# A change to a kernel

A Trainium2 kernel in raw Bass. Each change is traced through the code before it is run; then its result is given, and at the end why.

## The inputs

From the reference program:

~~~python
D_MODEL = 1024
BATCH = 1
SEQ = 256
DEPTH = 1
CTX_LEN = 256
GRID_W = 64
A_HEADS = 4
A_DK = 128
A_DV = 128
A_KW = A_HEADS * A_DK
A_VW = A_HEADS * A_DV
A_CHUNK = 64
B_GROUPS = 4
B_GW = 128
B_W = B_GROUPS * B_GW
B_CHUNK = 2 * GRID_W
D_FF = -(-8 * D_MODEL // (3 * 256)) * 256
N_MOD = 6
EPS = 1e-6
CTX_STATE_COLS = 2 * A_KW + A_VW
SPLIT_IDX = (A_KW, 2 * A_KW, 2 * A_KW + A_VW, 3 * A_KW + A_VW, 3 * A_KW + 2 * A_VW,
             3 * A_KW + 2 * A_VW + B_W, 3 * A_KW + 2 * A_VW + 2 * B_W,
             3 * A_KW + 2 * A_VW + 2 * B_W + D_MODEL)
IN_COLS = 3 * A_KW + 2 * A_VW + 2 * B_W + 2 * D_MODEL
DEPTH_2 = 2
GLA_HEADS = 4
GLA_DK = 128
GLA_DV = 256
GLA_GATE_RANK = 16
GLA_GATE_TAU = 16.0
GLA_CHUNK = 64
GLA_PROJ = GLA_HEADS * (2 * GLA_DK + 2 * GLA_DV) + GLA_GATE_RANK
SWA_HEADS = 16
SWA_KV_HEADS = 4
SWA_GROUP = SWA_HEADS // SWA_KV_HEADS
SWA_HEAD_DIM = 64
SWA_WINDOW = 128
SWA_BLOCK = 128
ROT_DIM = SWA_HEAD_DIM // 4
ROPE_THETA = 500000.0
def setup_inputs(seed=0):
    out = dict(first_inputs(seed))
    for name, value in second_inputs(seed + 1).items():
        if name != "x":
            out[name + "_2"] = value
    return out
def setup_inputs(seed=0):
    import zlib
    import numpy as np
    out = dict(_drawn_inputs(seed))
    spreads = {}
    factors = {'ctx': 6.684,
     'c_ctx': 8.0,
     'b_mod': 3.808,
     'g_norm_a': 3.344,
     'ln_v_g': 5.54,
     'ln_v_b': 8.0,
     'b_s': 3.652,
     'norm_g_2': 3.778,
     'gla_b_g2_2': 4.394,
     'gla_norm_g_2': 7.933,
     'kv_mod_b_2': 6.692,
     'kv_norm_g_2': 8.0,
     'swa_sinks_2': 64.0,
     'final_norm_g_2': 8.841}
    for name, (base, spread) in spreads.items():
        noise = np.random.default_rng([zlib.crc32(name.encode()), seed]).standard_normal(out[name].shape)
        drawn = base * np.exp(spread * noise) if base else spread * noise
        out[name] = __import__('jax').numpy.asarray(drawn.astype(out[name].dtype))
    for name, factor in factors.items():
        out[name] = (out[name] * factor).astype(out[name].dtype)
    return out
~~~

## The kernel

This version passes the check below. Parts that the changes do not touch are left out, as marked.

~~~python
from contextlib import ExitStack
import numpy as np
from concourse import bass, mybir
D, T, P, KT = 1024, 256, 128, 8
FF = 2816
FT = FF // P
HEADS, CHUNK, NCH = 4, 64, 4
RING = 4
SLOT = 2048
EXPERTS, PH, TOPK = 16384, 8, 16
EPS = 1e-6
PAIRS = EXPERTS // (2 * P)
# ... lines 13 to 30 left out
        self.sems = sems
# ... lines 32 to 35 left out
    def skip(self, name, n):
        self.seen[name] = self.seen.get(name, 0) + n
    def more(self, name, n=1):
        self.skip(name, n)
        return self.value(name, self.seen[name])
    def refill(self, name):
        self.fills[name] = self.fills.get(name, 0) + 1
        return self.fills[name] > 1
    def freed(self, name):
        return self.value(name, self.fills[name] - 1)
    def stepped(self):
        self.steps += 1
        return self.value("dve_step", self.steps)
# ... lines 49 to 68 left out
def build(nc, a, out):
    f32, u32, i32 = mybir.dt.float32, mybir.dt.uint32, mybir.dt.int32
    ALU, ACT, AX = mybir.AluOpType, mybir.ActivationFunctionType, mybir.AxisListType
    MUL, ADD, SUB = ALU.mult, ALU.add, ALU.subtract
    ctx = ExitStack()
    with ctx:
        def sb(name, shape, dt=f32):
            return ctx.enter_context(nc.sbuf_tensor(name, shape, dt))
        ctx_at = -(-nc.sbuf_base // 32) * 32
        ctxT = sb("ctxT", [P, KT, T])
        h_at = nc.sbuf_base
        H = sb("H", [P, KT, 2 * T])
        ring_at = nc.sbuf_base
        ring = sb("ring", [P, RING, SLOT])
        xT = sb("xT", [P, KT, T])
# ... lines 84 to 97 left out
        lbs = sb("lbs", [P, 2, 8])
        nrm_at = nc.sbuf_base
        nrm = sb("nrm", [P, 2, T])
# ... lines 101 to 106 stand in the diff
            return vec[:, VEC[name][0]:VEC[name][1]]
        def C(name):
# ... lines 109 to 118 left out
        def kt(ap, k=KT):
            return ap.rearrange("p (k t) -> p k t", k=k)
        mod_pair = H[:, :, :].rearrange("p k t -> p (k t)").rearrange("p (s c) -> p s c", s=2)
        hT = H[:, :, :].rearrange("p k t -> p (k t)")[:, 0:KT * T].rearrange("p (k t) -> p k t", k=KT)
        hT2 = H[:, :, :].rearrange("p k t -> p (k t)")[:, KT * T:2 * KT * T].rearrange("p (k t) -> p k t", k=KT)
        Hc, Hx = H[:, :, 0:T], H[:, :, T:2 * T]
        ident, ones, iota = C("ident"), C("ones"), C("iota")
        BK = [ctx.enter_context(nc.psum_tensor(f"bank{i}", [P, 512], f32)) for i in range(8)]
        NAMES = (["consts_in", "x_in", "ctx_in", "mix_in", "sub_in", "wgl_in", "pos_in", "wg2_in", "cact", "act_step", "dve_step",
                  "mod_acc", "mod_quad", "mod_used", "mod_v", "mod_turn", "mod_bank", "proj", "turn", "bank4", "bank5", "sq", "ms", "var", "std", "h",
                  "q_hi", "q_lo", "hi", "split", "lb", "gate", "gates_f", "logf", "expo", "exps", "lin_in",
                  "scores", "masked", "dstate", "state", "o_sum", "o_bank0", "o_bank1", "osq", "oms", "ovar", "ostd", "odiag", "orep",
                  "o_done", "wctx", "s0", "s0_in", "vln", "sgu", "merged", "rows", "y_out", "out_done", "trig",
# ... lines 132 to 138 stand in the diff
        M1 = cut([("fg0", 2048), ("fg1", 2048), ("cum0", 2048), ("cum1", 2048),
# ... lines 140 to 148 left out
        xin_hi = nc.alloc_sbuf_tensor_at("xin_hi", [P, 2, SLOT], f32r, offset=arena_at + 4 * 4096)
# ... lines 150 to 158 left out
        M4 = cut([("kS", 1024), ("vS", 512), ("vP", 2048), ("cosT", 256), ("sinT", 256), ("qS", 2048), ("tR", 512),
# ... lines 160 to 166 left out
        yN = arena[:, 0:2048].rearrange("p (a d) -> p a d", a=2)
# ... lines 168 to 174 left out
        hP = M5["hP"].rearrange("p (k t) -> p k t", k=KT)
# ... lines 176 to 187 left out
        def peer_sections(l):
            queries = [(a["peer_wq"][l], PH, "q_lo", 1)]
# ... lines 190 to 196 stand in the diff
                    + [(a["w_in"], 9, "proj", 2), (a["w_mod"], 2, "mod_acc", 1), (a["w_in"], 5, "proj", 2)]
# ... lines 198 to 211 left out
        for dram, panels, signal, _ in SECTIONS:
# ... lines 213 to 221 left out
        for _, panels, signal, _ in SECTIONS:
# ... lines 223 to 227 left out
        for _, panels, signal, per in SECTIONS:
# ... lines 229 to 259 left out
        def _(sync):
# ... lines 261 to 268 stand in the diff
            def load(src):
                nonlocal n
                if n >= RING:
# ... lines 272 to 277 stand in the diff
                    sync.dma_start(mix_in, a["mix"]).then_inc(sems["mix_in"], 16)
            for dram, panels, signal, per in SECTIONS:
# ... lines 280 to 314 left out
                sync.wait_ge(sems["proj"], total["proj"] + BLOCKS)
# ... lines 316 to 338 left out
        def _(pe):
# ... lines 340 to 342 left out
            def next_panel():
                n = panel[0]
                pe.wait_ge(sems[f"loaded{n % RING}"], e.more(f"loaded{n % RING}", 16))
                panel[0] += 1
                return slot(n)
# ... lines 348 to 353 left out
            def mod_first(panels):
                pe.wait_ge(sems["cact"], e.more("cact"))
                if e.refill("mod_bank"):
                    pe.wait_ge(sems["mod_bank"], e.freed("mod_bank"))
                done = []
                def turned():
                    n = done[-1]
                    pe.wait_ge(sems["mod_row"], len(done))
                    for c in range(2 * n, 2 * n + 2):
                        mm(BK[6][:, 2 * c:2 * c + 2], mod_rows[0:2, c * P:(c + 1) * P], ident[0:2, 0:2], start=True, stop=True)
                def own_turned(x):
                    pe.wait_ge(sems["mod_v"], x + 1)
                    for j in range(2):
                        for s in range(2):
                            c = 2 * (2 * OWN[x] + j) + s
                            last = mm(BK[6][:, c:c + 1], own_sums[:, x, s, j * P:(j + 1) * P], ones[:, 0:1], start=True, stop=True)
                    return last
                for n in range(panels):
                    if n in OWN:
                        e.skip(f"loaded{panel[0] % RING}", 16)
                        panel[0] += 1
                        continue
                    w = next_panel().rearrange("p (k c) -> p k c", k=KT)
                    q = len(done)
                    for k in range(KT):
                        last = mm(BK[q % 4][0:2, 0:2 * P], cact[:, k:k + KT + 1:KT], w[:, k, :], start=(k == 0), stop=(k == KT - 1))
                    last.then_inc(sems["mod_acc"], 1)
                    if q:
                        turned()
# ... lines 383 to 388 stand in the diff
            def mod_between(n):
                for _ in range(n):
                    e.skip(f"loaded{panel[0] % RING}", 16)
                    panel[0] += 1
            def mod_fold(panels):
                if e.refill("mod_bank"):
                    pe.wait_ge(sems["mod_bank"], e.freed("mod_bank"))
                pe.wait_ge(sems["mod_quad"], e.more("mod_quad", panels))
# ... lines 397 to 400 left out
            def turn_over(times):
                name = f"bank{4 + e.tile % 2}"
                if e.fills.get(name):
# ... lines 404 to 417 stand in the diff
                for n in range(panels):
                    w = next_panel().rearrange("p (k c) -> p k c", k=ks)
                    for j in range(tiles):
                        bank = ring_bank()
                        for k in range(ks):
                            if first and n == 0 and j == 0:
                                fresh(k, int(first), name)
                            last = mm(bank[:, 0:width], w[:, k, j * P:(j + 1) * P], rhs(k), start=(k == 0), stop=(k == ks - 1))
                        last.then_inc(sems["proj"], 1)
# ... lines 427 to 433 left out
                        last.then_inc(sems["proj"], 1)
# ... lines 435 to 466 left out
            def lin_out(m, h, dirs, E, vcols, s0):
# ... lines 468 to 482 left out
                for x in range(E):
                    for d in range(dirs):
                        qd = kt(m[f"qd{d}"] if dirs == 2 else m["qi0"], 4)
                        for r in range(NCH):
# ... lines 487 to 493 left out
                            last = mm(o[:, x * T + c * CHUNK:x * T + (c + 1) * CHUNK], st[:, x * P:(x + 1) * P],
                                      qd[:, h, c * CHUNK:(c + 1) * CHUNK], start=False, stop=(r == NCH - 1),
                                      skip_group_check=True)
# ... lines 497 to 513 left out
            def lin_spread(diag):
                pe.wait_ge(sems["odiag"], e.more("odiag"))
                for n in range(8):
# ... lines 517 to 526 stand in the diff
                pe.wait_ge(sems["sub_in"], e.more("sub_in", 16))
                qT = M5["qT"].rearrange("p (s t) -> p s t", s=16)
                sel = M5["sel"].rearrange("p (b r n) -> p b r n", b=2, r=3)
                def rank_bank(n):
                    if e.refill(f"rank_bank{n % 4}"):
                        pe.wait_ge(sems[f"rank_bank{n % 4}"], e.freed(f"rank_bank{n % 4}"))
# ... lines 533 to 558 left out
                    last.then_inc(sems["proj"], 1)
# ... lines 560 to 580 left out
                            last.then_inc(sems["proj"], 1)
# ... lines 582 to 625 left out
                    last.then_inc(sems["rows" if j else "w_free0"], 1)
# ... lines 627 to 638 left out
                    value_rows(j % 2, False, j == 3)
                for r in range(2):
# ... lines 641 to 648 stand in the diff
                proj_cols(1, lambda k: H[:, k, :], 2 * T, first=(2 if n == 0 else 0))
                mod_between(2)
            for _ in range(2):
# ... lines 652 to 667 left out
                        last.then_inc(sems["proj"], 1)
# ... lines 669 to 671 left out
                        pe.wait_ge(sems["xin_hi"], 2 * (p - XF) + 2)
                        if p == XF:
                            pe.wait_ge(sems["x_hi"], 2)
                            pe.wait_ge(sems["x_lo"], 2)
# ... lines 676 to 682 left out
                            pe.wait_ge(sems["xin_lo"], p - XF + 1)
# ... lines 684 to 686 left out
                    last.then_inc(sems["proj"], 1)
# ... lines 688 to 773 left out
                        last.then_inc(sems["proj"], 1)
                pe.wait_ge(sems["up_hi"], 2 * p + 2)
                if p == 0:
                    pe.wait_ge(sems["up_lo"], 1)
# ... lines 778 to 787 left out
                            pe.wait_ge(sems["up_lo"], p + 1)
# ... lines 789 to 795 left out
            def down(n, j, d, a_, b_):
                w = wd_split[:, n % 2, a_, :].rearrange("p (j d) -> p j d", j=2)
                return mm(BK[d // 2][:, d % 2 * T:(d % 2 + 1) * T], w[:, j, d * P:(d + 1) * P], hf_split[:, b_, 2 * n + j, :],
                          start=(n == j == a_ == b_ == 0 and d % 2 == 0), stop=(n == FT // 2 - 1 and j == 1 and a_ == 1),
                          skip_group_check=True)
            for n in range(FT // 2 - 1):
                next_panel()
                pe.wait_ge(sems["hf_lo"], n + 1)
                for j in range(2):
                    pe.wait_ge(sems["wd_hi"], 2 * n + j + 1)
                    for a_, b_ in ((0, 0), (0, 1), (1, 0)):
                        if a_ == 1:
                            pe.wait_ge(sems["wd_lo"], 2 * n + j + 1)
                        for d in range(KT):
                            last = down(n, j, d, a_, b_)
                last.then_inc(sems["rows"], 1)
# ... lines 812 to 814 left out
            pe.wait_ge(sems["hf_lo"], FT // 2)
            pe.wait_ge(sems["wd_hi"], FT)
            pe.wait_ge(sems["wd_lo"], FT)
            for d in range(KT):
                for j in range(2):
                    for a_, b_ in ((0, 0), (0, 1), (1, 0)):
                        last = down(FT // 2 - 1, j, d, a_, b_)
                if d % 2:
                    last.then_inc(sems["down"] if d < 7 else sems["rows"], 1)
# ... lines 824 to 831 stand in the diff
            turn_over(4)
# ... lines 833 to 860 left out
                    last.then_inc(sems["proj"], 1)
# ... lines 862 to 882 left out
            og_tiles(4)
# ... lines 884 to 890 stand in the diff
            def kq_tile(m, h):
                if m % 2 == 0:
                    kq_panel[0] = next_panel().rearrange("p (k c) -> p k c", k=KT)
# ... lines 894 to 898 left out
                last.then_inc(sems["proj"], 1)
            def rot(n, back):
                pe.wait_ge(*e.tile_out(back))
                src = kS[:, n, :] if n < 4 else qS[:, n - 4, :]
# ... lines 903 to 914 left out
                last.then_inc(sems["proj"], 1)
# ... lines 916 to 920 left out
            def att_scores(h):
# ... lines 922 to 927 left out
                    pe.wait_ge(sems["att_sfree"], e.more("att_sfree"))
                mm(b[:, 0:P], q[:, 0:P], kS[r, g, 0:P], start=True, stop=True)
                mm(b[:, P:3 * P], q[:, P:2 * P], kS[r, g, 0:2 * P], start=True, stop=True).then_inc(sems["att_s"], 1)
            def att_out(h):
# ... lines 932 to 934 left out
                if s == 0:
                    if e.refill(f"att_bank{j % 2}"):
                        pe.wait_ge(sems[f"att_bank{j % 2}"], e.freed(f"att_bank{j % 2}"))
                mm(b[:, 0:P], vP[:, 0, g, s, :], pT[:, h % 2, 0:P], start=(s == 0), stop=False, skip_group_check=True)
# ... lines 939 to 944 stand in the diff
                    q_at.append(e.tile)
# ... lines 946 to 950 left out
                    att_scores(2 * (j - 2) + 1)
# ... lines 952 to 975 stand in the diff
                for tt in range(2):
# ... lines 977 to 981 left out
        def _(act):
            e = Counts(sems)
            A = act.activation
            def evac(name, dst, func, width=T, split=None, **kw):
# ... lines 986 to 988 left out
                src = BK[b][:, 0:width]
# ... lines 990 to 1004 stand in the diff
                if shift is not None:
                    for k in range(KT):
                        act.wait_ge(sems["hs"], e.more("hs"))
# ... lines 1008 to 1017 stand in the diff
            def lin_copy(m, h, E):
                oT, osq = kt(m["oT"], 4 * E), kt(m["osq"] if E == 2 else m["tA"], 4 * E)
                act.wait_ge(sems["o_sum"], e.more("o_sum"))
                src = BK[2 + h % 2][:, 0:E * T].rearrange("p (x t) -> p x t", x=E)
                A(oT[:, h * E:(h + 1) * E, :], src, ACT.Copy)
                A(osq[:, h * E:(h + 1) * E, :], src, ACT.Square).then_inc(sems[f"o_bank{h % 2}"], 1)
            def lin_root(stats):
                act.wait_ge(sems["ovar"], e.more("ovar"))
                A(stats, stats, ACT.Sqrt).then_inc(sems["ostd"], 1)
            def peer(l, scale_col, shift):
                def hi_q(h):
                    m = QUERY[l][h]
                    act.wait_ge(sems[f"loaded{m % RING}"], 16 * (m // RING + 1 + (PAIRS * l if m % RING < 2 else 0)))
                    for j in range(2):
                        half = slice(j * D, (j + 1) * D)
                        A(q_split[:, h % 2, 0, half], slot(m)[:, half], ACT.Copy).then_inc(sems["q_hi"], 1)
                if l == 0:
# ... lines 1035 to 1041 stand in the diff
                    A(h_split[:, 0, k, :], hP[:, k, :], ACT.Identity, bias=modc[:, shift + k:shift + k + 1]).then_inc(sems["h"], 1)
                qT = M5["qT"].rearrange("p (s t) -> p s t", s=16)
# ... lines 1044 to 1099 left out
                        act.wait_ge(sems["proj"], done + b - 1)
# ... lines 1101 to 1131 left out
                    act.wait_ge(sems["rows" if b % 2 else "w_free0"], (FT // 2 if b % 2 else 0) + PAIRS * l + 1)
# ... lines 1133 to 1137 left out
                        act.wait_ge(sems["rows" if b % 2 else "w_free0"],
                                    i * 2 + ((FT // 2 if b % 2 else 0) + PAIRS * l + b // 2))
# ... lines 1140 to 1145 left out
            A(lbs[:, 0, :], lbs[:, 0, :], ACT.Sigmoid).then_inc(sems["gate"], 1)
            for src, dst, there in ((ctxT, Hc, "ctx_in"), (xT, Hx, "x_in")):
# ... lines 1148 to 1156 stand in the diff
                    A(dst[:, k, :], dst[:, k, :], ACT.Identity, bias=modc[:, shift + k:shift + k + 1]).then_inc(sems["h"], 1)
            def forgets(d, hs):
                for h in hs:
# ... lines 1160 to 1163 left out
            def ctx_weights(d):
                act.wait_ge(sems["cums"], e.more("cums"))
# ... lines 1166 to 1168 left out
                last.then_inc(sems["wexp"], 1)
# ... lines 1170 to 1223 left out
                    A(xin_hi[:, p % 2, part], slot(m)[:, part], ACT.Copy).then_inc(sems["xin_hi"], 1)
# ... lines 1225 to 1228 left out
                    act.wait_ge(sems["x_free"], 1)
                    for j in range(2):
                        part = slice(4 * j, 4 * j + 4)
                        A(x_split[:, 0, part, :], Hx[:, part, :], ACT.Copy).then_inc(sems["x_hi"], 1)
# ... lines 1233 to 1256 left out
            act.wait_ge(sems["vvar"], e.more("vvar"))
# ... lines 1258 to 1268 left out
            e.tiles("proj", 16)
# ... lines 1270 to 1274 left out
                    A(wd_split[:, p % 2, 0, half], slot(m)[:, half], ACT.Copy).then_inc(sems["up_hi"], 1)
# ... lines 1276 to 1281 left out
                act.wait_ge(sems["hs"], e.more("hs"))
# ... lines 1283 to 1286 left out
                A(hf_split[:, 0, 2 * n:2 * n + 2, :], hf[:, 2 * n:2 * n + 2, :], ACT.Copy).then_inc(sems["hf_hi"], 1)
# ... lines 1288 to 1292 left out
                    A(wd_split[:, n % 2, 0, half], slot(m)[:, half], ACT.Copy).then_inc(sems["wd_hi"], 1)
# ... lines 1294 to 1303 left out
                e.tiles("proj", 2)
                act.wait_ge(sems["proj"], e.seen["proj"])
# ... lines 1306 to 1313 left out
            for n in range(2, FT // 2):
                act.wait_ge(sems["rows"], n - 1)
                hi_down(n)
            e.skip("rows", FT // 2)
            for k in range(KT):
# ... lines 1319 to 1324 stand in the diff
            for k in range(KT):
                act.wait_ge(sems["hs"], e.more("hs"))
                A(hT[:, k, :], hT[:, k, :], ACT.Identity, bias=modc[:, k:k + 1]).then_inc(sems["h"], 1)
# ... lines 1328 to 1330 left out
            A(M3["glT"][0:16, :], BK[evac_gl][0:16, 0:T], ACT.Copy).then_inc(sems[f"bank{evac_gl}"], 1)
# ... lines 1332 to 1348 left out
            A(M3["dec"][:, 0:16].rearrange("p (h c) -> p h c", h=4), chunks(M3["cum0"])[:, :, :, CHUNK - 1], ACT.Exp,
              scale=tau).then_inc(sems["exps"], 1)
# ... lines 1351 to 1377 left out
                    act.wait_ge(sems["hs"], e.more("hs"))
# ... lines 1379 to 1408 left out
                    A(kt(M4["oS"], 8)[:, j, :], BK[2 + j % 2][:, 0:T], ACT.Copy).then_inc(sems[f"att_bank{j % 2}"], 1)
# ... lines 1410 to 1426 left out
            rows = out.rearrange("o (a p) d -> p (o a) d", p=P)
# ... lines 1428 to 1436 left out
        def _(dve):
            e = Counts(sems)
            TT, TS, STT = dve.tensor_tensor, dve.tensor_scalar, dve.scalar_tensor_tensor
            def ring_tile(name):
                b = 4 + e.tile % 2
                e.tile += 1
                dve.wait_ge(sems[name], e.more(name))
# ... lines 1444 to 1450 stand in the diff
                    dve.wait_ge(sems["mod_acc"], q + 1)
                    dve.tensor_copy(mod_rows[0:2, n * 2 * P:(n + 1) * 2 * P], BK[q % 4][0:2, 0:2 * P]).then_inc(sems["mod_row"], 1)
                    copied.append(n)
                def own(x, s):
                    r = panel[0] % RING
                    if s == 0:
                        dve.wait_ge(sems[f"loaded{r}"], e.more(f"loaded{r}", 16))
                    w, acc = ring[:, r, :].rearrange("p (k c) -> p k c", k=KT), own_sums[:, x, s, :]
                    for k in range(KT):
                        col = cact[:, s * KT + k:s * KT + k + 1]
                        if k == 0:
                            ins = TS(acc, w[:, 0, :], col, None, MUL)
                        else:
                            dve.wait_ge(sems["dve_step"], e.stepped())
                            ins = STT(acc, w[:, k, :], col, acc, MUL, ADD)
                        if k < KT - 1:
                            ins.then_inc(sems["dve_step"], 1)
                    if s:
# ... lines 1469 to 1481 stand in the diff
                TT(modc[:, 0:2 * panels], both[:, :, 0], bias, ADD)
                TT(modc[:, 48:48 + 2 * panels], both[:, :, 1], bias, ADD).then_inc(sems["mod_bank"], 1)
                dve.wait_ge(sems["mod_bank"], mod_uses[0] + 1)
                mod_uses[0] += 1
            slots = []
            def mod_between(n, c_col, first=0, last=KT):
                if first == 0:
                    slots.clear()
                    for _ in range(n):
                        r = panel[0] % RING
                        panel[0] += 1
                        dve.wait_ge(sems[f"loaded{r}"], e.more(f"loaded{r}", 16))
                        slots.append(r)
                wrapped = n == 2 and slots[1] < slots[0]
                part = ring[:, 0:RING:RING - 1, :] if wrapped else ring[:, slots[0]:slots[0] + n, :]
                w = part.rearrange("p s (k c) -> p s k c", k=KT)
                acc, turned = macc[:, 0:n, :], (nrm[:, 0:2, :] if n == 2 else macc[:, 1:2, :])
                for k in range(first, last):
                    col = cact[:, c_col + k:c_col + k + 1]
                    ins = TS(acc, w[:, :, 0, :], col, None, MUL) if k == 0 else STT(acc, w[:, :, k, :], col, acc, MUL, ADD)
                    if k < KT - 1:
                        ins.then_inc(sems["dve_step"], 1)
                        dve.wait_ge(sems["dve_step"], e.stepped())
                if last < KT:
                    return
                ins.then_inc(sems["mod_acc"], n)
                mods_done[0] += n
                dve.wait_ge(sems["mod_acc"], mods_done[0])
                dve.transpose(turned.rearrange("p s c -> p (s c)"), acc.rearrange("p s c -> p (s c)")).then_inc(sems["dve_step"], 1)
                dve.wait_ge(sems["dve_step"], e.stepped())
                to = quad[:, summed[0]:summed[0] + n, :, :].rearrange("p n j w -> p n (j w)")
                dve.tensor_reduce(to[:, ::-1, :] if wrapped else to, turned.rearrange("p s (b q) -> p s b q", q=32),
                                  AX.X, ADD).then_inc(sems["mod_quad"], n)
                summed[0] += n
# ... lines 1516 to 1527 left out
            def used(n):
                for _ in range(n):
                    e.skip(f"loaded{panel[0] % RING}", 16)
                    panel[0] += 1
            def make_gain(i, scale, g):
# ... lines 1533 to 1540 stand in the diff
                for k in range(KT):
                    ins = STT(dst[:, k, :], src[:, k, :], g[:, k:k + 1], nrm[:, 0, :], MUL, MUL)
                    if shift:
# ... lines 1544 to 1552 stand in the diff
                dve.wait_ge(*e.tile_out())
            lins = [0, 0]
            def lin(m, dirs, E, root_buf, dv, s0, last_steps, behind=None):
                sc = m["sc"].rearrange("p (b q n) -> p b q n", b=2, q=4)
                oT = kt(m["oT"], 4 * E)
                for h in range(HEADS):
# ... lines 1559 to 1561 left out
                    for d in range(dirs):
                        for hf in range(2):
                            rows, cols = slice(64 * hf, 64 * hf + 64), slice(64 * hf, 64 * hf + 64)
                            src = BK[h % 2][:, :].rearrange("p (q n) -> p q n", q=4)
# ... lines 1566 to 1580 left out
                                ins.then_inc(sems["dve_step"], 1)
                                dve.wait_ge(sems["dve_step"], e.stepped())
# ... lines 1583 to 1590 left out
                    dve.wait_ge(sems["xin_hi"], 2 * (p - XF) + j + 1)
                    ins = TT(ring_lo[:, XIN[p] % RING, part], slot(XIN[p])[:, part], xin_hi[:, p % 2, part].bitcast(f32), SUB)
                ins.then_inc(sems["xin_lo"], 1)
            def roots(stats, diag, dv):
                dve.wait_ge(sems["oms"], e.more("oms"))
                TS(stats, BK[0][:, 0:8], 1.0 / dv, EPS, MUL, ADD).then_inc(sems["ovar"], 1)
                dve.wait_ge(sems["ostd"], e.more("ostd"))
                dve.reciprocal(stats, stats).then_inc(sems["dve_step"], 1)
                dve.wait_ge(sems["dve_step"], e.stepped())
                TT(diag.rearrange("p (n q) -> p n q", n=8), ident.unsqueeze(1).broadcast_to([P, 8, P]),
                   stats.unsqueeze(2).broadcast_to([P, 8, P]), MUL).then_inc(sems["odiag"], 1)
# ... lines 1602 to 1608 left out
                ins.then_inc(sems["dve_step"], 1)
                dve.wait_ge(sems["dve_step"], e.stepped())
# ... lines 1611 to 1626 left out
                dve.reciprocal(root_buf, root_buf).then_inc(sems["dve_step"], 1)
                dve.wait_ge(sems["dve_step"], e.stepped())
                for b in range(8):
                    if b >= 4:
                        dve.wait_ge(sems["dve_step"], gate_block(b))
                    TT(oT[:, b, :], oT[:, b, :], root_buf[:, b // 2 * T:(b // 2 + 1) * T], MUL).then_inc(sems["o_done"], 1)
            iota16 = iota[:, 0:16].unsqueeze(1).broadcast_to([P, P, 16])
            def peer(l):
# ... lines 1635 to 1639 left out
                        ).then_inc(sems["h_lo"], 1)
# ... lines 1641 to 1652 left out
                    ins.then_inc(sems["dve_step"], 1)
                    dve.wait_ge(sems["dve_step"], e.stepped())
# ... lines 1655 to 1661 left out
                    ins.then_inc(sems["dve_step"], 1)
                    dve.wait_ge(sems["dve_step"], e.stepped())
                    for _, rest, values, indices in rows:
                        ins = dve.max_index(indices[:, 8:16], values[:, 8:16], rest)
                    ins.then_inc(sems["dve_step"], 1)
# ... lines 1667 to 1683 left out
                        dve.wait_ge(sems["dve_step"], e.steps)
# ... lines 1685 to 1690 left out
                        ins.then_inc(sems["dve_step"], 1)
                        dve.wait_ge(sems["dve_step"], e.stepped())
                        first8(rows).then_inc(sems["dve_step"], 1)
                        dve.wait_ge(sems["dve_step"], e.stepped())
                    elif name == "place":
                        dve.wait_ge(sems["dve_step"], e.steps)
                        TT(M5["sm"][:, 0:8], cv[:, :, 0], cv[:, :, 0], ALU.max).then_inc(sems["dve_step"], 1)
                        dve.wait_ge(sems["dve_step"], e.stepped())
# ... lines 1699 to 1822 left out
                    e.end_loop(V_PAIRS[l])
# ... lines 1824 to 1829 stand in the diff
                else:
# ... lines 1831 to 1836 stand in the diff
            e.step()
            g = V("lb_gamma").rearrange("p (l n) -> p l n", l=2)
            TT(lbs[:, 0, :], g[:, 0, :], g[:, 1, :], SUB).then_inc(sems["lb"], 1)
            dve.wait_ge(sems["gate"], e.more("gate"))
# ... lines 1841 to 1855 stand in the diff
            dve.wait_ge(sems["x_in"], e.more("x_in", 16))
            for k in range(KT):
                STT(Hc[:, k, :], ctxT[:, k, :], gain[:, 1, k:k + 1], macc[:, 0, :], MUL, MUL).then_inc(sems["hs"], 1)
                ins = STT(Hx[:, k, :], xT[:, k, :], gain[:, 0, k:k + 1], nrm[:, 0, :], MUL, MUL)
                ins.then_inc(sems["hs"], 1)
            dve.wait_ge(sems["hs"], 2 * KT)
# ... lines 1862 to 1867 left out
            def scans(d):
# ... lines 1869 to 1874 left out
                ins.then_inc(sems["cums"], 1)
                TS(fg[d], fg[d], -1.0, 1.0, MUL, ADD).then_inc(sems["dve_step"], 1)
                dve.wait_ge(sems["cums"], d + 1)
                dve.wait_ge(sems["dve_step"], e.stepped())
            def exponents(d):
# ... lines 1880 to 1882 left out
                    dve.wait_ge(sems["exps"], e.more("exps"))
# ... lines 1884 to 1904 stand in the diff
            mod_between(2, 0)
            for d in range(2):
                dve.wait_ge(sems["wexp"], e.more("wexp"))
                TT(kt(W_[d], 4), kt(W_[d], 4), fg[d][:, :, 0:T], MUL).then_inc(sems["wctx"], 1)
# ... lines 1909 to 2213 left out
            for j in range(11):
# ... lines 2215 to 2222 left out
                        att_div(h)
# ... lines 2224 to 2230 stand in the diff
            norm(xT, xT, V("final_norm_g"), False)
        @block.gpsimd
        def _(pool):
            e = Counts(sems)
            pool.dma_start(subT, a["subT"][0]).then_inc(sems["sub_in"], 16)
            pool.wait_ge(sems["modulated"], 1)
# ... lines 2237 to 2335 left out
~~~

## The check

Each version is built for the chip and then run in the instruction-level simulator with its race detector on. The run must end, and the outputs must be finite and agree with the reference within bounds. A version can fail by a data race, a semaphore race, a deadlock, NaN or inf, wrong values, a read of memory that it has not written, or a refusal by the build. The simulator fills memory that was never written with NaN and refuses most reads of bytes that still belong to an earlier tile. The race detector takes semaphore waits and drains, with what follows from them, as order. Queue order serves between TensorE's matmuls and transposes, except in the row-tile case below; on another engine it does not order a compute instruction's write after an earlier compute instruction's read, whatever the distance. It also counts as data races, when nothing orders them, two engines on one PSUM bank and 32-partition quadrant, reads included; two matmuls from different row tiles of one tiling mode into one bank and quadrant; and two Pool instructions in which different Q7 cores both read or both write the same 16 partitions, the cores being counted from each operand's start partition. A wait on an engine's compute instruction covers its earlier compute instructions. Most reads of SBUF or PSUM bytes last written under another tensor's name are refused, padding included.

## Change 1, to the kernel above

~~~diff
--- before.py
+++ after.py
@@ -101,6 +101,7 @@
         macc = sb("macc", [P, 3, T])
         quad = sb("quad", [P, 30, 2, 4])
         fold = sb("fold", [P, 224])
+        eps = sb("eps", [P, 1])
         arena_at = nc.sbuf_base
         arena = sb("arena", [P, 32768])
         def V(name):
@@ -132,7 +133,7 @@
                   "roped", "rope_in", "att_s", "att_max", "att_exp", "att_p", "att_o", "att_bank0", "att_bank1",
                   "peer_sm", "peer_ex", "routes", "ranked", "rank_bank0", "rank_bank1", "rank_bank2", "rank_bank3",
                   "p2", "p2_act", "square", "g_mm", "g_gate", "g_store", "negated", "mixed", "w_hi", "w_ready", "w_free0", "vpad",
-                  "mod_row", "mod_cols", "att_sfree", "hs", "vvar", "vstd", "modulated", "wexp", "cums", "zln", "up_hi", "up_lo", "h_lo", "hf_hi", "hf_lo", "wd_hi", "wd_lo", "down", "x_new", "xstd", "xin_hi", "xin_lo", "x_free", "x_hi", "x_lo", "mod_in0", "mod_in1", "mod_in2", "mod_in3"]
+                  "mod_row", "mod_cols", "att_sfree", "hs", "vvar", "vstd", "modulated", "wexp", "cums", "zln", "up_hi", "up_lo", "h_lo", "hf_hi", "hf_lo", "wd_hi", "wd_lo", "down", "x_new", "xstd", "xin_hi", "xin_lo", "x_free", "x_hi", "x_lo", "eps", "early", "mod_in0", "mod_in1", "mod_in2", "mod_in3"]
                  + [f"loaded{i}" for i in range(RING)])
         sems = {n: ctx.enter_context(nc.semaphore(n)) for n in NAMES}
         block = ctx.enter_context(nc.Block())
@@ -190,7 +191,7 @@
             return queries + [((a["peer_u"][l], a["peer_v"][l]), 2 * PAIRS, None, 0)]
         V_PAIRS = (14, 2)
         DOWN_MODS = 5
-        OWN = (2, 5)
+        OWN = (0, 3)
         SECTIONS = ([(a["w_mod"], 1, "mod_v" if n in OWN else "mod_acc", 1) for n in range(8)]
                     + [(a["w_in"], 1, "proj", 2), (a["w_mod"], 2, "mod_acc", 1)] * 4
                     + [(a["w_in"], 1, "proj", 4), (a["w_mod"], 2, "mod_acc", 1)] * 2
@@ -261,8 +262,6 @@
             e = Counts(sems)
             sync.dma_start(vec[:, :], a["vec"]).then_inc(sems["consts_in"], 16)
             sync.dma_start(con[:, :], a["con"]).then_inc(sems["consts_in"], 16)
-            sync.dma_start(ctxT[:, :, :], a["ctxT"]).then_inc(sems["ctx_in"], 16)
-            sync.dma_start(xT[:, :, :], a["xT"]).then_inc(sems["x_in"], 16)
             n, freed, layer = 0, [], 0
             total = {"proj": 0, "mod_acc": 0, "mod_v": 0, "rows": 0, "up_lo": 0, "q_lo": 0}
             at = {id(a["mod_w1"]): 16}
@@ -272,6 +271,9 @@
                     sync.wait_ge(sems[freed[n - RING][0]], freed[n - RING][1])
                 sync.dma_start(slot(n), src).then_inc(sems[f"loaded{n % RING}"], 16)
                 n += 1
+                if n == 2:
+                    sync.dma_start(ctxT[:, :, :], a["ctxT"]).then_inc(sems["ctx_in"], 16)
+                    sync.dma_start(xT[:, :, :], a["xT"]).then_inc(sems["x_in"], 16)
                 if n == 8:
                     sync.dma_start(masks[:, :, :, :], a["masks"]).then_inc(sems["mix_in"], 16)
                     sync.dma_start(wsT, a["wsT"]).then_inc(sems["mix_in"], 16)
@@ -383,6 +385,9 @@
                     if q + 1 >= 4:
                         pe.wait_ge(sems["mod_row"], q - 2)
                     done.append(n)
+                    if q == 0:
+                        norm(Hc)
+                        norm(Hx)
                 own_turned(0)
                 turned()
                 own_turned(1).then_inc(sems["mod_cols"], 1)
@@ -404,14 +409,15 @@
                     pe.wait_ge(sems[name], e.value(name, e.fills[name]))
                 for _ in range(times):
                     mm(BK[4 + e.tile % 2][:, :], ones, con[:, 0:512], start=True, stop=True)
-            def norm(src):
-                for k in range(KT):
+            def norm(src, blocks=range(KT)):
+                for k in blocks:
                     pe.wait_ge(sems["sq"], e.more("sq"))
                     if k == 0:
-                        if e.refill("var"):
-                            pe.wait_ge(sems["var"], e.freed("var"))
+                        if e.refill("std"):
+                            pe.wait_ge(sems["std"], e.freed("std"))
                     last = mm(BK[7][:, 0:T], ones, src[:, k, :], start=(k == 0), stop=(k == KT - 1))
-                last.then_inc(sems["ms"], 1)
+                if k == KT - 1:
+                    last.then_inc(sems["ms"], 1)
             def fresh(k, blocks=1, name="h"):
                 pe.wait_ge(sems[name], e.more(name, blocks))
             def proj_cols(panels, rhs, width, ks=KT, tiles=2, cols=P, first=False, name="h"):
@@ -517,10 +523,14 @@
                     last = mm(BK[n // 4][:, n % 4 * P:(n % 4 + 1) * P], ones, diag[:, n * P:(n + 1) * P], start=True, stop=True)
                 last.then_inc(sems["orep"], 1)
             def rows_out():
-                turn_over(2)
-                pe.wait_ge(sems["y_out"], e.more("y_out"))
+                turn_over(1)
                 for k in range(KT):
+                    if k % 4 == 0:
+                        pe.wait_ge(sems["y_out"], e.more("y_out", 2))
                     turn([yN[:, tt, k * P:(k + 1) * P] for tt in range(2)])
+                    if k >= 2:
+                        norm(hT, [k - 2])
+                norm(hT, [KT - 2, KT - 1])
             def peer(l):
                 norm(hP)
                 turn_over(4)
@@ -641,8 +651,6 @@
                     e.skip(f"loaded{r}", 16 * PAIRS)
                 rows_out()
             pe.wait_ge(sems["consts_in"], e.more("consts_in", 32))
-            norm(Hc)
-            norm(Hx)
             mod_first(8)
             turn_over(2)
             for n in range(4):
@@ -824,8 +832,8 @@
             for k in range(KT):
                 pe.wait_ge(sems["sq"], e.more("sq"))
                 if k == 0:
-                    e.refill("var")
-                    pe.wait_ge(sems["var"], e.freed("var"))
+                    e.refill("std")
+                    pe.wait_ge(sems["std"], e.freed("std"))
                 mm(BK[7][:, 0:T], ones, hT[:, k, :], start=(k == 0), stop=(k == KT - 1), skip_group_check=True)
                 last = mm(BK[7][:, T:2 * T], ones, hT2[:, k, :], start=False, stop=(k == KT - 1), skip_group_check=True)
             last.then_inc(sems["ms"], 1)
@@ -884,7 +892,6 @@
             o8 = kt(M3["oT"], 8)
             proj_cols(4, lambda k: o8[:, k, :], T, first=True, name="o_done")
             peer(0)
-            norm(hT)
             turn_over(4)
             kS, qS = kt(M4["kS"], 4), kt(M4["qS"], 8)
             kq_panel = [None]
@@ -939,6 +946,17 @@
                 mm(b[:, P:2 * P], vP[:, 0, g, s, :], pT[:, h % 2, P:2 * P], start=False, stop=False, skip_group_check=True)
                 last = mm(b[:, P:2 * P], vP[:, 1, g, s, :], pT[:, h % 2, 2 * P:3 * P], start=False, stop=(s == 1), skip_group_check=True)
                 last.then_inc(sems["att_o"], 1)
+            oS = kt(M4["oS"], 8)
+            w_out = []
+            def out_early(t, blocks):
+                if not w_out:
+                    w_out.append(next_panel().rearrange("p (k c) -> p k c", k=KT))
+                for k in blocks:
+                    pe.wait_ge(sems[f"att_bank{k % 2}"], k // 2 + 1)
+                    last = mm(BK[6 + t][:, 0:T], w_out[0][:, k, t * P:(t + 1) * P], oS[:, k, :], start=(k == 0), stop=(k == KT - 1),
+                              skip_group_check=True)
+                if blocks[-1] == KT - 1:
+                    last.then_inc(sems["proj"], 1)
             q_at, turned_at = [], []
             for j in range(11):
                 if j < 8:
@@ -952,24 +970,35 @@
                 if j >= 3:
                     for h in (2 * (j - 3), 2 * (j - 3) + 1):
                         pe.wait_ge(sems["att_p"], e.more("att_p"))
+                        if h == 12:
+                            out_early(0, [0, 1, 2, 3])
+                        if h == 14:
+                            out_early(0, [4])
+                            out_early(1, [0, 1, 2, 3])
+                        if h == 15:
+                            out_early(0, [5])
+                            out_early(1, [4, 5])
                         turned_at.append(e.tile)
                         turn([pS[:, h % 2, n * P:(n + 1) * P] for n in range(3)])
                         if h == 1:
                             pe.wait_ge(sems["vpad"], e.more("vpad"))
                         if h:
                             att_out(h - 1)
+            for t in range(2):
+                out_early(t, [6])
             att_out(15)
-            pe.wait_ge(sems["att_bank0"], e.more("att_bank0", 4))
-            pe.wait_ge(sems["att_bank1"], e.more("att_bank1", 4))
-            oS = kt(M4["oS"], 8)
+            for t in range(2):
+                out_early(t, [7])
             for n in range(4):
-                proj_cols(1, lambda k: oS[:, k, :], T)
+                if n:
+                    proj_cols(1, lambda k: oS[:, k, :], T)
                 if n == 0:
                     mod_between(2)
                 if n == 2:
+                    pe.wait_ge(sems["early"], 2)
+                if n == 2:
                     mod_fold(4)
             peer(1)
-            norm(hT)
             turn_over(5)
             for x in range(2):
                 pe.wait_ge(sems["h"], e.more("h", KT // 2))
@@ -990,15 +1019,18 @@
                 if split:
                     src = src.rearrange("p (t n) -> p t n", t=split)
                 A(dst, src, func, **kw).then_inc(sems[f"bank{b}"], 1)
-            def squares(src, dst, name):
+            def squares(src, dst, name, early=0):
                 for k in range(KT):
-                    if name:
+                    if k < early:
+                        e.skip(name, 1)
+                        act.wait_ge(sems["early"], k + 1)
+                    elif name:
                         e.tiles(name, 1)
                         act.wait_ge(*e.tile_out())
                     A(dst[:, k, :], src[:, k, :], ACT.Square).then_inc(sems["sq"], 1)
             def std_root():
-                act.wait_ge(sems["var"], e.more("var"))
-                A(nrm[:, 1, :], nrm[:, 0, :], ACT.Sqrt).then_inc(sems["std"], 1)
+                act.wait_ge(sems["ms"], e.more("ms"))
+                A(nrm[:, 1, :], BK[7][:, 0:T], ACT.Sqrt, scale=1.0 / D, bias=eps[:, 0:1]).then_inc(sems["std"], 1)
             def norm(src, dst, shift, name=None):
                 squares(src, dst, name)
                 std_root()
@@ -1008,10 +1040,8 @@
                         A(dst[:, k, :], dst[:, k, :], ACT.Identity, bias=modc[:, shift + k:shift + k + 1]).then_inc(sems["h"], 1)
             def rows_out(n, y):
                 act.wait_ge(sems["rows"], e.more("rows", n))
-                for tt in range(2):
-                    for x in range(2):
-                        last = A(y[:, tt, x * 512:(x + 1) * 512], BK[2 * tt + x][:, :], ACT.Copy)
-                last.then_inc(sems["y_out"], 1)
+                for x in range(2):
+                    A(y[:, 0, x * 512:(x + 1) * 512], BK[x][:, :], ACT.Copy).then_inc(sems["y_out"], 1)
             def lin_turned(m, h, dirs):
                 for d in range(dirs):
                     evac("turn", kview(m, h, d, dirs), ACT.Copy, split=2)
@@ -1035,7 +1065,7 @@
                     act.wait_ge(sems["o_done"], 1 + 8)
                 hi_q(0)
                 hi_q(1)
-                squares(xT, hP, "proj")
+                squares(xT, hP, "proj", early=2 * l)
                 std_root()
                 for k in range(KT):
                     act.wait_ge(sems["hs"], e.more("hs"))
@@ -1148,9 +1178,10 @@
                 act.wait_ge(sems[there], e.more(there, 16))
                 for k in range(KT):
                     A(dst[:, k, :], src[:, k, :], ACT.Square).then_inc(sems["sq"], 1)
+            act.wait_ge(sems["eps"], 1)
             for root in (macc[:, 0, :], nrm[:, 0, :]):
-                act.wait_ge(sems["var"], e.more("var"))
-                A(root, root, ACT.Sqrt).then_inc(sems["std"], 1)
+                act.wait_ge(sems["ms"], e.more("ms"))
+                A(root, BK[7][:, 0:T], ACT.Sqrt, scale=1.0 / D, bias=eps[:, 0:1]).then_inc(sems["std"], 1)
             for k in range(KT):
                 for dst, shift in ((Hc, 48), (Hx, 0)):
                     act.wait_ge(sems["hs"], e.more("hs"))
@@ -1319,6 +1350,7 @@
                 act.wait_ge(sems["x_new"], k + 1)
                 A(hT[:, k, :], xT[:, k, :], ACT.Square)
                 A(hT2[:, k, :], xT[:, k, :], ACT.Square, scale=V("g_final")[:, k:k + 1]).then_inc(sems["sq"], 1)
+            e.skip("ms", 1)
             act.wait_ge(sems["var"], e.more("var"))
             A(nrm[:, 1, :], nrm[:, 1, :], ACT.Sqrt, scale=1.0 / D).then_inc(sems["std"], 1)
             A(nrm[:, 0, :], nrm[:, 0, :], ACT.Sqrt).then_inc(sems["xstd"], 1)
@@ -1444,7 +1476,7 @@
                 return BK[b], sems[f"bank{b}"]
             panel = [0]
             mods, summed = [0], [0]
-            def mod_first(panels, bias):
+            def mod_first(panels, bias, roots):
                 copied = []
                 def row(n):
                     q = len(copied)
@@ -1469,13 +1501,17 @@
                         panel[0] += 1
                         ins.then_inc(sems["mod_v"], 1)
                 rows = [n for n in range(panels) if n not in OWN]
-                for x in range(2):
-                    used(OWN[x] - panel[0])
-                    for s in range(2):
-                        row(rows[2 * x + s])
-                        own(x, s)
+                used(OWN[0] - panel[0])
+                own(0, 0)
+                own(0, 1)
+                row(rows[0])
+                roots()
+                used(OWN[1] - panel[0])
+                own(1, 0)
+                row(rows[1])
+                own(1, 1)
                 used(panels - panel[0])
-                for n in rows[4:]:
+                for n in rows[2:]:
                     row(n)
                 dve.wait_ge(sems["mod_cols"], 1)
                 both = BK[6][:, 0:4 * panels].rearrange("p (n s) -> p n s", s=2)
@@ -1533,8 +1569,7 @@
                 STT(gain[:, i, :], modc[:, scale:scale + 8], 1.0, g, ADD, MUL).then_inc(sems["dve_step"], 1)
                 dve.wait_ge(sems["dve_step"], e.stepped())
             def norm(src, dst, g, shift):
-                dve.wait_ge(sems["ms"], e.more("ms"))
-                TS(nrm[:, 0, :], BK[7][:, 0:T], 1.0 / D, EPS, MUL, ADD).then_inc(sems["var"], 1)
+                e.skip("ms", 1)
                 dve.wait_ge(sems["std"], e.more("std"))
                 dve.reciprocal(nrm[:, 0, :], nrm[:, 1, :]).then_inc(sems["dve_step"], 1)
                 dve.wait_ge(sems["dve_step"], e.stepped())
@@ -1544,9 +1579,13 @@
                         ins.then_inc(sems["hs"], 1)
                     elif k % 4 == 3:
                         ins.then_inc(sems["h"], 4)
-            def residual(name, gate, also={}):
+            def residual(name, gate, also={}, early=0):
                 for k in range(KT):
-                    bank, free = ring_tile(name)
+                    if k < early:
+                        dve.wait_ge(sems[name], e.more(name))
+                        bank, free = BK[6 + k], sems["early"]
+                    else:
+                        bank, free = ring_tile(name)
                     STT(xT[:, k, :], bank[:, 0:T], modc[:, gate + k:gate + k + 1], xT[:, k, :], MUL, ADD).then_inc(free, 1)
                     if k in also:
                         also[k]()
@@ -1824,6 +1863,9 @@
                 value_blocks(1 + 2 * V_PAIRS[l], PAIRS // 2 - 1 - 2 * V_PAIRS[l])
                 e.skip("loaded0", 16 * PAIRS)
                 e.skip("loaded1", 16 * PAIRS)
+                dve.wait_ge(sems["rows"], FT // 2 + PAIRS * (l + 1))
+                for x in range(2):
+                    dve.tensor_copy(yN[:, 1, x * 512:(x + 1) * 512], BK[2 + x][:, :]).then_inc(sems["y_out"], 1)
                 bias = V("mod_b_2")
                 if l == 0:
                     mod_out((modc[:, 40:48], 0, bias[:, 40:48]), (kvm[:, 0:16], 8, V("kv_mod_b")), (modc[:, 0:32], 24, bias[:, 48:80]))
@@ -1831,6 +1873,7 @@
                     mod_out((modc[:, 40:48], 0, bias[:, 88:96]))
                 residual("turn", 40)
             dve.wait_ge(sems["consts_in"], e.more("consts_in", 32))
+            dve.memset(eps[:, :], EPS).then_inc(sems["eps"], 1)
             dve.memset(fold[:, :], 0.0).then_inc(sems["dve_step"], 1)
             dve.wait_ge(sems["dve_step"], e.stepped())
             dve.tensor_reduce(fold[:, 96:128], ident.rearrange("p (b c) -> p c b", b=4), AX.X, ADD).then_inc(sems["dve_step"], 1)
@@ -1841,15 +1884,14 @@
             TS(lbs[:, 1, :], lbs[:, 0, :], -1.0, 1.0, MUL, ADD).then_inc(sems["dve_step"], 1)
             dve.wait_ge(sems["dve_step"], e.stepped())
             dve.wait_ge(sems["cact"], e.more("cact"))
-            for root in (macc[:, 0, :], nrm[:, 0, :]):
-                dve.wait_ge(sems["ms"], e.more("ms"))
-                TS(root, BK[7][:, 0:T], 1.0 / D, EPS, MUL, ADD).then_inc(sems["var"], 1)
-            for root in (macc[:, 0, :], nrm[:, 0, :]):
-                dve.wait_ge(sems["std"], e.more("std"))
-                ins = dve.reciprocal(root, root)
-            ins.then_inc(sems["dve_step"], 1)
-            dve.wait_ge(sems["dve_step"], e.stepped())
-            mod_first(8, V("b_mod")[:, 0:16])
+            def first_roots():
+                e.skip("ms", 2)
+                for root in (macc[:, 0, :], nrm[:, 0, :]):
+                    dve.wait_ge(sems["std"], e.more("std"))
+                    ins = dve.reciprocal(root, root)
+                ins.then_inc(sems["dve_step"], 1)
+                dve.wait_ge(sems["dve_step"], e.stepped())
+            mod_first(8, V("b_mod")[:, 0:16], first_roots)
             make_gain(1, 56, V("g_mix"))
             make_gain(0, 8, V("g_mix"))
             dve.wait_ge(sems["ctx_in"], e.more("ctx_in", 16))
@@ -1884,21 +1926,19 @@
                 for h in range(4):
                     STT(chunks(M1["tA"])[:, h], last[:, h], -0.5, x4[:, h], MUL, ADD)
                 TT(chunks(M1["tB"]), last, x4, SUB).then_inc(sems["expo"], 1)
-            used(1)
-            mod_between(2, 0)
-            used(1)
+            for _ in range(2):
+                used(1)
+                mod_between(2, 0)
             e.tiles("proj", 4)
             gates(0)
-            mod_between(2, 0)
             dve.wait_ge(sems["mix_in"], e.more("mix_in", 48))
             scans(0)
             exponents(0)
-            used(1)
-            mod_between(2, 0)
-            used(1)
+            for _ in range(2):
+                used(1)
+                mod_between(2, 0)
             e.tiles("proj", 4)
             gates(1)
-            mod_between(2, 0)
             scans(1)
             exponents(1)
             used(1)
@@ -2224,7 +2264,7 @@
                 if j >= 3:
                     e.tiles("turn", 2)
             used(6)
-            residual("proj", 16, {k: lambda k=k: mod_between(2, 16, k * 4, k * 4 + 4) for k in range(2)})
+            residual("proj", 16, {k: lambda k=k: mod_between(2, 16, k * 4, k * 4 + 4) for k in range(2)}, early=2)
             used(3)
             mod_out((modc[:, 32:40], 0, V("mod_b_2")[:, 80:88]))
             peer(1)
~~~

### Trace

1. The hunks, in order:
   - `eps` [P,1] is added before `arena`, and semaphores `eps` and `early` are added.
   - `OWN` goes from (2, 5) to (0, 3).
   - The ctxT and xT loads move behind the second panel.
   - PE `mod_first` now holds `norm(Hc)` and `norm(Hx)`.
   - PE `norm` takes blocks and waits on `std` for BK7.
   - `rows_out` on PE interleaves turns and norm, and waits `y_out` twice. The joint norm waits on `std`.
   - `out_early` writes BK6 and BK7 during attention.
   - On ACT, `squares(early)`, square roots straight from BK7 with `bias=eps`, `rows_out` copying only BK0 and BK1, and one `ms` skip.
   - On DVE, a new `mod_first` order, no mean write in `norm`, `residual(early)`, copies of BK2 and BK3 into `yN`, the `eps` memset, `first_roots`, and reordered `mod_between`.

2. Space. `eps` adds 4 bytes per partition plus any padding, so growth is tiny. `arena_at` and `xin_hi` both follow `nc.sbuf_base`. The total cannot be formed. `eps` is written by `dve.memset(eps[:, :], EPS).then_inc(sems["eps"], 1)` and ACT waits `sems["eps"], 1` before its first use; later uses follow that wait.

3. Loads. `load` issues panels 0 and 1, then ctxT and xT, then panels 2 and 3. Panel 4 needs panel 0 freed by `mod_v` 1, which DVE gives after `own(0, 1)`. That needs `cact` and `loaded0`, behind DVE's earlier waits on `consts_in` and `gate`, so nothing blocks.

4. PE `mod_first` with `OWN = (0, 3)`. Panels 1, 2, 4, 5, 6, 7 get q = 0..5. At q=0 bank 0 is filled and `mod_acc` is 1; the two norms follow. DVE runs own(0,0), own(0,1), row(1) waiting `mod_acc` 1, then `first_roots` waiting `std` 1 and 2. PE at q=1 turns row 1 on `mod_row` 1, already given. At q=2 `turned` wants `mod_row` 2, from `row(rows[1])` after own(1,0), which needs only panel 3. At q=5 bank 1 is rewritten after a wait `mod_row` ≥ 2 made at q=4. The last `turned` wants 6, and DVE gives six. DVE panel: 0, 1, used(2) to 3, 4, used(4) to 8. This closes.

5. First norms. Does the second norm overwrite BK7 too early? `e.refill("std")` is true on the second fill and waits `std` 1, which ACT raises on its square root reading BK7. ACT writes `macc` and `nrm`; DVE takes the reciprocals only after `std`. At the joint norm fills is 4, so `std` 3. The peer norm then waits `std` 4, raised after `var`, which DVE raises; its exact BK7 reads are left out. The ACT `var` count is now 1 and the joint norm is the only printed user. ACT and DVE skips keep `ms` level. A PSUM source with an SBUF bias on ScalarE is legal.

6. `out_early`. At h=12, k=3 asks `att_bank1` ≥ 2, heads 6 and 7, and `att_out(7)` was issued at h=8. At h=14, k=4 asks `att_bank0` 3, heads 8 and 9, issued by h=10. At h=15, k=5 asks `att_bank1` 3, heads 10 and 11, issued at h=12. After the loop, [6] needs `att_out(13)` and [7] needs `att_out(15)`; both are issued. Where ACT places its copy relative to the evacuation for head 15 is left out, and so are the score banks. Two `proj` increments come out of the first panel as before.

7. Bank reuse after it. DVE reads BK6 and BK7 with `early` 1 and 2. `pe.wait_ge(sems["early"], 2)` stands before `mod_fold(4)` and before `peer(1)`. No engine counts these two tiles in `e.tile`: PE bypasses the ring, DVE skips `ring_tile`, and ACT uses `e.skip(name, 1)`. Parity and bank counts agree.

8. `rows_out`. Before, only ACT raised `y_out`, once. Now ACT does `A(y[:, 0, x * 512:(x + 1) * 512], BK[x][:, :], ACT.Copy).then_inc(sems["y_out"], 1)` for x = 0, 1. DVE does `dve.tensor_copy(yN[:, 1, x * 512:(x + 1) * 512], BK[2 + x][:, :]).then_inc(sems["y_out"], 1)` for x = 0, 1. Call these A0, A1, D0, D1.
   - PE at k=0 waits `e.more("y_out", 2)`, value base+2, then turns `yN[:, tt, 0:128]` for tt = 0 and 1. It needs A0 and D0.
   - At k=4 it waits base+4, which all four must meet.

9. Can base+2 be met otherwise? A0 with A1 reaches it, as does D0 with D1, or A0 with D0. Is anything printed that holds A1 behind D0? ACT waits only `rows`, then issues both copies. DVE waits only `sems["rows"], FT // 2 + PAIRS * (l + 1)`, then issues both. Neither waits for the other. The Trainium skill, "Trainium Architecture — The Big Picture", says that engines have their own streams and meet only through semaphores. So the wait for 2 does not say which two increments arrived. With A0 and A1 in, PE reads `yN[:, 1, 0:128]` before D0 has written it.

10. Does PE get D0 ordered through another wait before the turn? `turn_over(1)` waits only on ring banks, from earlier tiles. The DVE copy follows `value_blocks` and waits on this layer's last `rows`, which PE raises just before `rows_out`, so no earlier wait can cover D0. This happens in layer 0 and again in layer 1.

11. Norm interleave in `rows_out`. `norm(hT, [k - 2])` needs the square of block k-2, whose turn was issued two steps before. `ms` comes only with k=7. No cycle.

12. DVE reorder. Panels 9 and 10 sit in slots 1 and 2; panels 12 and 13 in slots 0 and 1. Panel 12 needs panel 8's `proj`, and 13 needs panel 9's `mod_acc` from the first `mod_between`. `gates(0)` is not needed by the first four tiles as far as printed, since DVE only skips them. No cycle is visible.

13. Weighing. Steps 2 to 7, 11 and 12 give no fault on the printed lines. Step 9 holds on every schedule as an ambiguity: unordered increments from ACT and DVE can meet the intermediate threshold of `y_out`. The unordered read of `yN` by PE is its consequence, and a report of that as a data race is the nearest alternative. The forecast is a semaphore race on `y_out` at the first `rows_out`.

Verdict before the run: it fails with a semaphore race (chance of passing: 6 in 100).

### Result

The version was refused by the build.

~~~text
AssertionError: SBUF tensor x_split_53 offset=97956 not aligned to 32
  line 2373, in kernel: build(nc, aps, out)
  line 149, in build: x_split = nc.alloc_sbuf_tensor_at("x_split", [P, 2, KT, T], f32r, offset=arena_at)
~~~

## Trying a fix

The message says that `x_split`, placed by `offset=arena_at`, starts at 97956, which is not a multiple of 32. 32 * 3061 is 97952, so the start is 4 bytes too far. `eps = sb("eps", [P, 1])` adds one fp32 per partition just before `arena_at = nc.sbuf_base`, and step 2 passed over that growth as tiny. The repair must keep `arena_at` a multiple of 32. Eight fp32 make 32 bytes and move it to 97984, which also serves `xin_hi` at `arena_at + 4 * 4096`.

The build stopped before anything ran, so steps 8 to 10 still stand: ACT and DVE both raise `y_out`, and a count of 2 does not name the writers. A separate semaphore for the DVE copies keeps the two-part start and names both halves.

~~~diff
--- before.py
+++ after.py
@@ -102,5 +102,5 @@
         quad = sb("quad", [P, 30, 2, 4])
         fold = sb("fold", [P, 224])
-        eps = sb("eps", [P, 1])
+        eps = sb("eps", [P, 8])
         arena_at = nc.sbuf_base
         arena = sb("arena", [P, 32768])
@@ -135,5 +135,5 @@
                   "p2", "p2_act", "square", "g_mm", "g_gate", "g_store", "negated", "mixed", "w_hi", "w_ready", "w_free0", "vpad",
                   "mod_row", "mod_cols", "att_sfree", "hs", "vvar", "vstd", "modulated", "wexp", "cums", "zln", "up_hi", "up_lo", "h_lo", "hf_hi", "hf_lo", "wd_hi", "wd_lo", "down", "x_new", "xstd", "xin_hi", "xin_lo", "x_free", "x_hi", "x_lo", "eps", "early", "mod_in0", "mod_in1", "mod_in2", "mod_in3"]
-                 + [f"loaded{i}" for i in range(RING)])
+                  + ["y_dve"] + [f"loaded{i}" for i in range(RING)])
         sems = {n: ctx.enter_context(nc.semaphore(n)) for n in NAMES}
         block = ctx.enter_context(nc.Block())
@@ -527,5 +527,6 @@
                 for k in range(KT):
                     if k % 4 == 0:
-                        pe.wait_ge(sems["y_out"], e.more("y_out", 2))
+                        pe.wait_ge(sems["y_out"], e.more("y_out"))
+                        pe.wait_ge(sems["y_dve"], e.more("y_dve"))
                     turn([yN[:, tt, k * P:(k + 1) * P] for tt in range(2)])
                     if k >= 2:
@@ -1866,5 +1867,5 @@
                 dve.wait_ge(sems["rows"], FT // 2 + PAIRS * (l + 1))
                 for x in range(2):
-                    dve.tensor_copy(yN[:, 1, x * 512:(x + 1) * 512], BK[2 + x][:, :]).then_inc(sems["y_out"], 1)
+                    dve.tensor_copy(yN[:, 1, x * 512:(x + 1) * 512], BK[2 + x][:, :]).then_inc(sems["y_dve"], 1)
                 bias = V("mod_b_2")
                 if l == 0:
~~~

The arena starts at 97984 and ends at 229056, under the 229376 bytes of 224 KiB, and the memset fills all eight columns. Each of `y_out` and `y_dve` rises twice per layer from one engine, and PE waits for one more of each at k = 0 and k = 4, so the counts close. The risks are allocations and semaphores in left-out lines, the score banks beside BK6 and BK7, and another fault that the build refusal hid. Chance of passing: 66 in 100.

The patched version passed the check.

The run confirms an aligned base and finds no fault in the patched version, which was not run on a chip. The patch cures the build fault. No run tested the `y_dve` hunks alone, so a report on `y_out` is not proven. It makes `eps` 28 bytes per partition larger and takes a semaphore, and gives up no overlap of the change. Rounding `arena_at` up to 32, as `ctx_at` is, would align the offsets too, but no run tried it. It serves only if `arena` itself starts on the rounded byte, and the printed lines do not show where `sb` places it.

## Why change 1 failed

In this kernel a tensor placed at an explicit offset must start on a multiple of 32, as the message puts it for `x_split`. `arena_at` takes the running base unrounded, so before the change it was aligned only because the tensor allocated just before it ended on a multiple of 32.

The second hazard, which no run reported, rests on another rule: where the increments are equal, an uncounted one is safe only when ordered after the wait or after the increments that it counted. The second ACT increment was ordered after neither when the wait counted one from each engine.

On a chip. The build refuses this version, so no program exists and nothing reaches a chip.

The trace in hindsight. Step 2 went wrong. It wrote "`eps` adds 4 bytes per partition plus any padding, so growth is tiny" and treated the placement as a question of space only. It noticed that `arena_at` follows `nc.sbuf_base` but never tested what a moved base does to a tensor placed by explicit offset. The code printed `xin_hi` at `offset=arena_at + 4 * 4096`, and `ctx_at = -(-nc.sbuf_base // 32) * 32` rounds to 32 before use while `arena_at` does not. Together they gave reason to check the base against 32.

Steps 8 to 10 describe a separate hazard, which the code supports but no run showed by itself. The patched version does not have it, since DVE raises `y_dve` and PE waits on each semaphore by itself. Ranking it first in step 13 was wrong, because a build refusal precedes any run. Step 13 also carried the miss of step 2 forward when it counted step 2 among those that "give no fault on the printed lines".

To carry over. When a small tensor is inserted before a point where `nc.sbuf_base` is saved and reused as an explicit offset, take its bytes per partition modulo 32 and check that the saved base stays aligned, however small the growth.
